# A change to a kernel

A Trainium2 kernel in raw Bass. Each change is traced through the code before it is run; then its result is given, and at the end why.

## The inputs

From the reference program:

~~~python
D_MODEL = 1024
BATCH = 1
SEQ = 512
DEPTH = 1
GRID_W = 64
CTX_LEN = 256
MIX_WIDTH = D_MODEL
POOL_WIDTH = MIX_WIDTH // 2
N_POOL_GROUPS = 4
POOL_GROUP_DIM = POOL_WIDTH // N_POOL_GROUPS
POOL_WINDOWS = (2, 4, 8, 16)
ATTN_WIDTH = MIX_WIDTH - POOL_WIDTH
N_HEADS = 8
HEAD_DIM = ATTN_WIDTH // N_HEADS
NA_KH = 8
NA_KW = 16
NA_QB = 16
NA_KB = 32
NA_NCB = GRID_W // NA_QB
D_FF = 4 * D_MODEL
N_MOD = 6
EPS = 1e-6
N_MEM = 256
MLA_HEADS = 4
QK_NOPE = 128
QK_ROPE = 64
QK_HEAD = QK_NOPE + QK_ROPE
V_HEAD = 128
Q_LORA = 384
KV_LORA = 256
ROPE_THETA = 10000.0
Q_BLOCK = 128
HG_HEADS = 4
HG_DK = 128
HG_DV = 128
HG_CHUNK = 64
MEM_HEADS = 4
MEM_HEAD_DIM = 128
MLA_WIDTH = MLA_HEADS * V_HEAD
HG_KWIDTH = HG_HEADS * HG_DK
HG_WIDTH = HG_HEADS * HG_DV
MEM_WIDTH = MEM_HEADS * MEM_HEAD_DIM
MIX_WIDTH_2 = MLA_WIDTH + HG_WIDTH + MEM_WIDTH
D_FF_2 = -(-8 * D_MODEL // (3 * 256)) * 256
IN_WIDTH = Q_LORA + KV_LORA + QK_ROPE + 2 * HG_KWIDTH + 2 * HG_WIDTH + MEM_WIDTH
def setup_inputs(seed=0):
    out = dict(first_inputs(seed))
    for name, value in second_inputs(seed + 1).items():
        if name != "x":
            out[name + "_2"] = value
    return out
def setup_inputs(seed=0):
    import zlib
    import numpy as np
    out = dict(_drawn_inputs(seed))
    spreads = {}
    factors = {'rpb': 8.0,
     'q_a_norm_2': 3.98,
     'mla_q_norm_2': 4.108,
     'mla_k_norm_2': 4.073,
     'hg_lb_logits_2': 8.0,
     'hg_out_norm_2': 4.307,
     'mem_q_norm_2': 3.57,
     'mla_out_norm_2': 3.622,
     'mem_out_norm_2': 3.83,
     'norm_ffn_2': 2.766}
    for name, (base, spread) in spreads.items():
        noise = np.random.default_rng([zlib.crc32(name.encode()), seed]).standard_normal(out[name].shape)
        drawn = base * np.exp(spread * noise) if base else spread * noise
        out[name] = __import__('jax').numpy.asarray(drawn.astype(out[name].dtype))
    for name, factor in factors.items():
        out[name] = (out[name] * factor).astype(out[name].dtype)
    return out
~~~

## The kernel

This version passes the check below. Parts that the changes do not touch are left out, as marked.

~~~python
import itertools
from collections import namedtuple
import numpy as np
import concourse.bass as bass
from concourse import mybir
F32 = mybir.dt.float32
F32R = mybir.dt.float32r
U8 = mybir.dt.uint8
I32 = mybir.dt.int32
ALU = mybir.AluOpType
ACT = mybir.ActivationFunctionType
AX = mybir.AxisListType.X
EPS = 1e-6
# ... lines 14 to 20 stand in the diff
def _vec_layout():
    at = 0
    for name, n in (("b_mod", 48), ("g_pre_mix", 8), ("g_post_mix", 8), ("g_pre_mlp", 8), ("g_post_mlp", 8),
                    ("pool_scale", 4), ("norm_mix_2", 8), ("norm_mem_2", 8), ("q_a_norm_2", 3),
# ... lines 25 to 32 left out
WIDE = {"w_in": (12, 16), "w_mem_kv_2": (4, 8), "w_in_2": (14, 18), "w_ukv_2": (4, 8)}
HALF = {"w_mlp_out": 16, "w_down_2": 11, "w_out_2": 4}
def plan_weights():
    plan = []
    def tile(name, m, ks, raw=False):
# ... lines 38 to 40 left out
    def group(tiles, ks):
        plan.extend((name, k, m, False) for k in ks for name, m in tiles)
# ... lines 43 to 45 left out
    for sec in range(2, 6):
# ... lines 47 to 54 left out
        tile("w_out", m, range(8))
# ... lines 56 to 61 left out
            tile("w_mlp_in", 16 * half + m, range(8))
# ... lines 63 to 94 left out
def _wide(name, m):
    lo, hi = WIDE.get(name, (0, 0))
    return lo <= m < hi
def _tables():
    place, split, count, final = {}, {}, [], {}
    for at, b in enumerate(PLAN):
# ... lines 101 to 106 left out
    for at, b in enumerate(PLAN):
        here = False
        if b and not b[3] and not (_wide(b[0], b[2]) and (b[2] - WIDE[b[0]][0]) % 4 != 3):
            here = final[b[0], b[2], b[1] // HALF.get(b[0], 32)] == at or (at + 1) % CB == 0 or at + 1 == len(PLAN) or PLAN[at + 1] is None
        n += here
        raised.append(here)
        count.append(n)
    return place, split, count, raised
# ... lines 115 to 123 stand in the diff
    return COUNT[PLACE[name, k, m]]
def chunk_done(i):
    return COUNT[SPLIT_AT[i] * CB + CB - 1]
def number(name, k, m):
    return SPLIT[PLACE[name, k, m] // CB]
# ... lines 129 to 133 left out
        self.engine, self.met = engine, {}
    def wait_ge(self, sem, value):
        if value > self.met.get(sem.name, 0):
            self.engine.wait_ge(sem, value)
            self.met[sem.name] = value
# ... lines 139 to 162 left out
ADD_V = before(x=4, c=7, m=7, h3=7)
ADD_G = before(y=7, f=7, lat=3, om=3, x2=10)
HI = before(first=16, mix=8, hm=8, h2=8, b=32, h3=8, lat=5, ml=4, h4=8, fb=22)
MULT = before(hc=8, h2=8)
FULL = before(first=16, hm=8, h2=8)
# ... lines 168 to 184 left out
NEAR, MEM0, LAT0, MEM1, LAT1 = 16, 32, 48, 16, 32
# ... lines 186 to 197 left out
KS = (0, 64, 192, 256)
def _banks():
    of, n = {}, 0
    def turn(*tiles):
        nonlocal n
        for t in tiles:
            of[t] = n % 7
            n += 1
# ... lines 206 to 214 stand in the diff
    turn(*(("w_in_2", m) for m in (10, 11, 12, 13, 6, 7, 8, 9)), *(("vt", i) for i in range(4)))
    n = 0
    beside = [("w_in_2", m) for m in BESIDE] + [("rope", 2)] + [("w_uq_2", m) for m in (4, 5, 0, 1)]
    beside += [("rope", 0), ("w_uq_2", 2), ("rope", 1), ("w_uq_2", 3)]
    beside += [("w_ukv_2", m) for m in range(4)] + [("vl", 0), ("vl", 1), ("part", 0), ("part", 1), ("vl", 2), ("vl", 3)]
# ... lines 220 to 223 left out
    for half in range(2):
        for m in range(11):
            turn(("w_gate_2", 11 * half + m), ("w_up_2", 11 * half + m))
        turn(*(("w_down_2", 8 * half + m) for m in range(8)))
    return of
BANK = _banks()
def build(nc, xt, xn, ctxt, memt, pos, wall, vec, cst, invc, hmask, rpbw, poolw, out):
# ... lines 231 to 237 stand in the diff
        return nc.alloc_sbuf_tensor_at(name, shape, dt, offset=base + offset)
    xT = at("xT", 0, [128, 8, 512])
    hH = at("hH", 16 * K, [128, 8, 512], F32R)
    hL = at("hL", 32 * K, [128, 8, 512], F32R)
    raw = [at("raw", (48 + 4 * i) * K, [128, CB * 128]) for i in range(NRAW)]
    wH = [at("wH", (64 + 4 * i) * K, [128, CB * 128], F32R) for i in range(NHL)]
    wL = [at("wL", (76 + 4 * i) * K, [128, CB * 128], F32R) for i in range(NHL)]
    tm = [at("tmp", (88 + 2 * i) * K, [128, 512]) for i in range(4)]
    rs = [at("rs", (96 + 2 * i) * K, [128, 512]) for i in range(2)]
    acc = [at("acc", (100 + 2 * i) * K, [128, 512]) for i in range(2)]
# ... lines 248 to 250 left out
    ones = at("ones", t0 + 5312, [128, 128])
    mod = at("mod", t0 + 5824, [128, 48, 2])
    coef = at("coef", t0 + 6208, [128, 5, 8])
# ... lines 254 to 256 left out
    R = t0 + 6656
    macc = [at("macc", R + (88 + 4 * i) * K, [128, 1024]) for i in range(2)]
# ... lines 259 to 263 left out
    vE = at("vE", R + 16 * K, [128, 4, 512])
    xc = vE[:, :, :].rearrange("p a (b t) -> p (a b) t", t=256)
    qT = at("qT", R + 24 * K, [128, 4, 512])
    kT = at("kT", R + 32 * K, [128, 4, 512])
    kcT = at("kcT", R + 40 * K, [128, 4, 256])
    vO = at("vO", R + 44 * K, [128, 3, 512])
    vC = at("vC", R + 50 * K, [128, 2, 512])
# ... lines 271 to 277 stand in the diff
    xsq = at("xsq", R, [128, 8, 512])
    pa = [at("pa", Q + 2112 * i, [128, 528]) for i in range(2)]
    icn = at("icn", Q + 4224, [128, 4, 512])
    pw = at("pw", Q + 4224 + 8 * K, [128, 4, 128])
    bra = [at("bra", Q + 2880 * i, [128, 720]) for i in range(2)]
# ... lines 283 to 289 left out
    xm = at("xm", R + 24 * K, [128, 8, 256])
    hmH = at("hmH", R + 32 * K, [128, 8, 256], F32R)
    hmL = at("hmL", R + 40 * K, [128, 8, 256], F32R)
# ... lines 293 to 296 left out
    Z = R + 30 * K
# ... lines 298 to 300 left out
    hm = at("hm", Z + 32 * K, [128, 8, 128], U8)
# ... lines 302 to 329 left out
    banks = nc.alloc_psum_tensor("bank", [128, 8, 512], F32)
    bank = [banks[:, i, :] for i in range(8)]
    STAT = bank[7]
# ... lines 333 to 335 left out
    def vcs(name):
        p, n = VEC[name]
        return vecs[:, p:p + n]
# ... lines 339 to 361 left out
    def tensor_program():
        pe = Queue(nc.tensor)
        matmul, transpose = nc.tensor.matmul, nc.tensor.transpose
        freed = [None] * 8
        def claim(b):
            if freed[b]:
                pe.wait_ge(*freed[b])
            return bank[b]
        def weights(name, k, m, width=1):
# ... lines 371 to 373 left out
            lo, hi = p % CB * 128, (p % CB + width) * 128
# ... lines 375 to 379 left out
        def tile(name, m, ks, outs, part=None):
            for n, k in enumerate(ks):
                if part is not None and n not in part:
                    continue
                w_h, w_l, raise_ = weights(name, k, m)
                for o, x in outs:
                    x_h, x_l, sem, value = x(k)
                    pe.wait_ge(sem, value)
# ... lines 388 to 398 stand in the diff
                        mm.then_inc(s.product, 1)
                    if beside is not None:
                        beside(k, m)
        def rows(name, m0, ks, tokens, outs, beside=None):
            for n, k in enumerate(ks):
                w_h, w_l, raise_ = weights(name, k, m0, 4)
                for x, o in zip(tokens, outs):
# ... lines 406 to 409 left out
                    mm = matmul(o, x_l, w_h, start=False, stop=n == len(ks) - 1)
                if raise_:
                    mm.then_inc(s.product, 1)
                if beside is not None:
                    beside(k)
        def statistic(name, parts, n=512):
            o = claim(7)
            for i, (sq, lo, hi) in enumerate(parts):
                mm = matmul(o[:, 0:n], ones[lo:hi, :], sq, start=i == 0, stop=i == len(parts) - 1)
            mm.then_inc(s.summed, 1)
            freed[7] = s.root, logged(name)
        def scores(a, i, parts):
            o = claim(a.sc(i))
            for lhsT, rhs, c0, c1, first, last in parts:
                mm = matmul(o[:, c0:c1], lhsT, rhs, start=first, stop=last)
            mm.then_inc(s.scores, 1)
            freed[a.sc(i)] = s.expd, a.base + i + 1
        def turn(a, i):
            o = claim(a.pt(i))
            pe.wait_ge(s.scaled, a.base + i + 1)
            for c in range(0, a.w(i), 128):
                mm = transpose(o[:, c:c + 128], a.P[i % 3][:, c:c + 128], ident)
            mm.then_inc(s.turned, 1)
            freed[a.pt(i)] = s.turned_sb, a.base + i + 1
        def weigh(a, i, o, values):
            pe.wait_ge(s.turned_sb, a.base + i + 1)
            for n, v in enumerate(values):
                mm = matmul(o, v, a.PT[i % 2][:, 128 * n:128 * n + 128], start=n == 0, stop=n == len(values) - 1)
            mm.then_inc(s.weighed, 1)
        def first_rows(p):
            quarter, half = divmod(p, 2)
            place = ROW_PLACE[p]
            pe.wait_ge(row_in[place], 16 * row_turn(p))
            pe.wait_ge(s.silu_c, 1)
            pe.wait_ge(s.mod_row, quarter)
            for i in range(4):
                mm = matmul(bank[6][32 * i:32 * i + 32, :], cond[:, 4 * half + i, :],
                            rows_[place][:, i // 2, 512 * (i % 2):512 * (i % 2) + 512], start=half == 0, stop=half == 1)
            mm.then_inc(s.mod_mm, 1)
        def first_columns(quarter):
            o = claim(7)
            pe.wait_ge(s.sel, 3)
            pe.wait_ge(s.mod_row, quarter + 1)
            for j in range(4):
                mm = matmul(o[:, 2 * j:2 * j + 2], mrow[quarter % 2][:, 128 * j:128 * j + 128], sel[:, 2, :], start=True,
# ... lines 455 to 467 stand in the diff
            pe.wait_ge(s.add_v, ADD_V.x + j // 2 + 1)
            mm = matmul(o, ones[:, :], xsq[:, j, :], start=j == 0, stop=j == 6)
        mm.then_inc(s.summed, 1)
        freed[7] = s.root, logged("x")
# ... lines 472 to 477 left out
        freed[6] = s.mod_row, 4
        def X1(k):
# ... lines 480 to 482 left out
        def other_quarters(k, m):
# ... lines 484 to 487 left out
            if (k, m) in ((0, 5), (2, 5), (3, 5)):
                first_columns(1 + (0, 2, 3).index(k))
            if (k, m) == (3, 0):
# ... lines 491 to 497 stand in the diff
            if m >= 6:
                tile("w_in", m, range(8), [(claim(BANK["w_in", m]), X1)])
            freed[BANK["w_in", m]] = s.q, m - 3
# ... lines 501 to 515 left out
        def first_scores(k):
            if k == 6:
                near_scores(0)
        def value_rows_of_first():
# ... lines 520 to 526 stand in the diff
            pe.wait_ge(s.q, p + 1)
            pe.wait_ge(s.k, 2 * p + 2)
            outs = [claim(b), claim(b + 1)]
            q_ = [qT[64 * e:64 * e + 64, p, 128 * nb:128 * nb + 128] for e in range(2)]
            for e in range(2):
                matmul(outs[e][:, 0:256], q_[e], kT[64 * e:64 * e + 64, p, ks:ks + 256], start=True, stop=True)
            for e in range(2):
                matmul(outs[e][:, 256:512], q_[e], kcT[64 * e:64 * e + 64, p, :], start=True, stop=True
                       ).then_inc(s.scores, 1)
                freed[b + e] = s.expd, 2 * i + e + 1
        def near_turn(i):
            for e in range(2):
                o = claim(2 + e)
                pe.wait_ge(s.scaled, 2 * i + e + 1)
                for c in range(0, 512, 128):
                    mm = transpose(o[:, c:c + 128], P1[i % 3][:, e, c:c + 128], ident)
                mm.then_inc(s.turned, 1)
                freed[2 + e] = s.turned_sb, 2 * i + e + 1
        def near_values(i):
            p, nb = divmod(i, 4)
            ks, b = KS[nb], near_sum(i)
            if nb == 0:
                claim(b)
            pe.wait_ge(s.v_a, 3)
            pe.wait_ge(s.v_v, 3)
            if ks % 128:
                pe.wait_ge(s.vo_in, 96)
            pe.wait_ge(s.turned_sb, 2 * i + 2)
            local = [(vE, ks // 128 + n) if ks % 128 == 0 else (vO, (ks - 64) // 128 + n) for n in range(2)]
            for n, (v, row) in enumerate(local + [(vC, 0), (vC, 1)]):
                for e in range(2):
                    h = 2 * p + e
                    mm = matmul(bank[b][64 * e:64 * e + 64, 128 * nb:128 * nb + 128], v[:, row, 64 * h:64 * h + 64],
                                PT1[i % 2][:, e, 128 * n:128 * n + 128], start=n == 0, stop=n == 3)
                    if n == 3:
                        mm.then_inc(s.weighed, 1)
# ... lines 563 to 592 stand in the diff
            if (k, m) == (1, 3):
# ... lines 594 to 600 stand in the diff
        sums = claim(7)
        def residual_sums(k):
            pe.wait_ge(s.sq, SQ.xt + k + 1)
            matmul(sums, ones[:, :], tm[2 + k % 2][:, :], start=k == 0, stop=k == 7).then_inc(s.xt_sum, 1)
        rows("w_mem_kv_2", 4, range(8), tokens(hmH, hmL, XM, 2), outs, residual_sums)
        freed[7] = s.root, logged("pre_mlp")
        for i in range(2):
            freed[BANK["mem_v", i]] = s.v_mem, i + 1
        def X2(k):
            return hH[:, k, :], hL[:, k, :], s.rest_g if k % 2 else s.rest_v, REST.h2 + k // 2 + 1
# ... lines 611 to 617 stand in the diff
            for m in ms:
                tile("w_mlp_in", m, range(8), [(claim(BANK["w_mlp_in", m]), X2)])
                freed[BANK["w_mlp_in", m]] = s.relu, m + 1
            def XB(k):
                return bH[:, k % 16, :], bL[:, k % 16, :], s.lo, LO.b + k + 1
            for m in range(8):
# ... lines 624 to 626 left out
                if half == 0 and m < 4:
                    pe.wait_ge(s.mk_sq, m + 1)
                    statistic(f"mk{m}", [(tm[3][:, 0:256], 0, 128)], 256)
        pe.wait_ge(s.add_g, ADD_G.f + 7)
        statistic("post_mlp", [(acc[0][:, :], 0, 128)])
# ... lines 632 to 638 stand in the diff
            b = BANK["w_in_2", 6 + h]
            tile("w_in_2", 6 + h, range(8), [(claim(b), X3)])
            freed[b] = s.q_raw, h + 1
            if h == 0:
                pe.wait_ge(s.add_v, ADD_V.h3 + 7)
# ... lines 644 to 650 left out
        def recurrence(which):
            ee, aa, px = EE[which], AA[which], PX[which]
            for n, h in enumerate((which, which + 2)):
                mm0, cp0, g0, v0, a0 = 11 * n, 8 * n, 10 * n, 5 * n, 3 * n
                def level(j, lhs, rhs):
                    b = next(ring)
                    o = claim(b)
                    for c in range(4):
                        d = slice(128 * c, 128 * c + 128)
                        mm = matmul(o[:, d], lhs[:, d], rhs[:, d], start=True, stop=True)
                    mm.then_inc(r_mm[which], 1)
# ... lines 662 to 678 left out
                for c in range(3):
                    mm = transpose(o[:, 128 * c:128 * c + 128], ek[:, 128 * c:128 * c + 128], ident)
                mm.then_inc(r_mm[which], 1)
# ... lines 682 to 688 left out
                for c in range(3):
                    d = slice(128 * c, 128 * c + 128)
                    mm = matmul(o[:, d], ek[:, d], vt[:, c, 128 * h:128 * h + 128], start=True, stop=True)
# ... lines 692 to 698 left out
                for c in range(4):
                    d = slice(128 * c, 128 * c + 128)
                    mm = matmul(o[:, d], vt[:, c, 128 * h:128 * h + 128], aa[:, d], start=True, stop=c == 0)
                    if c:
                        mm = matmul(o[:, d], px[:, 0, 128 * (c - 1):128 * c], eq[:, d], start=False, stop=True)
# ... lines 704 to 731 left out
        def value_rows(n):
            outs = [claim(BANK["vl", 2 * n + i]) for i in range(2)]
            for k in range(2):
# ... lines 735 to 737 left out
                for i, o in enumerate(outs):
                    t = slice(256 * n + 128 * i, 256 * n + 128 * i + 128)
                    mm = products(o, x_h[:, t], x_l[:, t], w_h, w_l, k == 0, k == 1)
# ... lines 741 to 751 left out
        def dense(d):
# ... lines 753 to 770 left out
            elif d < 30:
                j = d - 28
                if j == 0:
                    o = claim(7)
                    pe.wait_ge(s.root, rooted("lk"))
                    for i in range(4):
                        mm = matmul(o[:, i:i + 1], rs[0][0:1, 128 * i:128 * i + 128], ones[0:1, 0:1], start=True,
# ... lines 778 to 857 left out
        for m in range(8):
            tile("w_out_2", m, range(4), [(claim(BANK["w_out_2", m]), MM)])
            freed[BANK["w_out_2", m]] = s.x2_s, m + 1
            if m == 0:
                pe.wait_ge(s.add_g, ADD_G.x2 + 3)
                statistic("ol", [(acc[0][:, :], 0, 128)])
        def X4(k):
            return gH[:, k, :], gL[:, k, :], s.lo, LO.h4 + k + 1
        for half in range(2):
# ... lines 867 to 873 stand in the diff
                    freed[BANK[name, m]] = (s.ga if name == "w_gate_2" else s.gu), m + 1
                ms = ms[2:]
            for m in ms:
                tile("w_gate_2", m, range(8), [(claim(BANK["w_gate_2", m]), X4)])
# ... lines 878 to 886 left out
    def scalar_program():
# ... lines 888 to 891 left out
        def ahead(name, k, m, chunks=NHL):
            nonlocal split_n
            while split_n < reach(name, k, m, chunks):
                i = split_n
                c = SPLIT_AT[i]
                n = sum(b is not None for b in PLAN[c * CB:c * CB + CB]) * 128
                act.wait_ge(raw_in[i % NRAW], 16 * (i // NRAW + 1))
                if i >= NHL:
                    act.wait_ge(s.product, chunk_done(i - NHL))
                activation(wH[i % NHL][:, 0:n], raw[i % NRAW][:, 0:n], ACT.Copy).then_inc(s.w_hi, 1)
                split_n += 1
# ... lines 903 to 905 left out
        def copy(dst, src, sem, scale=None):
            if scale is None:
                activation(dst, src, ACT.Copy).then_inc(sem, 1)
            else:
                activation(dst, src, ACT.Copy, scale=scale).then_inc(sem, 1)
        def root(name, features, dst, n=512, from_=None):
            if from_ is None:
                act.wait_ge(s.summed, summed(name))
            else:
                act.wait_ge(*from_)
            activation(dst[:, 0:n], STAT[:, 0:n], ACT.Ln, bias=eps[:, 0:1], scale=1.0 / features).then_inc(s.root, 1)
            act.wait_ge(s.root, logged(name))
            activation(dst[:, 0:n], dst[:, 0:n], ACT.Exp, scale=-0.5).then_inc(s.root, 1)
# ... lines 919 to 1012 left out
        def near_turned(i):
            act.wait_ge(s.weighed, max(0, 2 * i - 2))
            for e in range(2):
                act.wait_ge(s.turned, 2 * i + e + 1)
                copy(PT1[i % 2][:, e, :], bank[2 + e], s.turned_sb)
        def near_out(i):
            p, nb = divmod(i, 4)
            if nb == 3:
                act.wait_ge(s.weighed, 2 * i + 2)
                activation(hH[:, 4 + p, :].rearrange("p (r c) -> p c r", c=64),
                           bank[near_sum(i)].rearrange("p (c r) -> p c r", r=8), ACT.Copy).then_inc(s.hi, 1)
        act.wait_ge(s.mod_acc, 24)
# ... lines 1025 to 1037 stand in the diff
                g = i // 2
                act.wait_ge(s.pool_y, g + 1)
                copy(hH[:, g, :], up[:, g, 0:512], s.hi)
# ... lines 1041 to 1047 stand in the diff
            if m == 0:
                act.wait_ge(s.summed, summed("x"))
                square(acc[0][:, :], b, s.y_sq)
            else:
                t = 2 + m % 2
# ... lines 1053 to 1060 stand in the diff
                act.wait_ge(s.summed, summed("ctx"))
                square(acc[1][:, 0:256], xm[:, 0, :], s.m_sq)
            else:
                t = 2 + j % 2
# ... lines 1065 to 1077 stand in the diff
            if k == 2:
                root("mix", 1024, rs[1])
        for k in range(8):
            ahead("w_mem_kv_2", k, 4)
# ... lines 1082 to 1084 left out
            act.wait_ge(s.add_v, ADD_V.m + 7)
            act.wait_ge(s.add_g, ADD_G.y + 7)
            square(tm[t][:, :], xT[:, k, :], s.sq)
            held[t] = s.xt_sum, k + 1
            if k % 2:
                m = k // 2
                act.wait_ge(s.product, done("w_mem_kv_2", 7, m))
                copy(kM[:, m, :], bank[BANK["w_mem_kv_2", m]][:, 0:256], s.k_mem)
        act.wait_ge(s.full, FULL.hm + 8)
        root("pre_mlp", 1024, rs[0], from_=(s.xt_sum, 8))
        act.wait_ge(s.product, done("w_out", 7, 7))
        for j in range(8):
            act.wait_ge(s.mult, MULT.h2 + j + 1)
            activation(hH[:, j, :], tm[j % 2][:, :], ACT.Identity, bias=mod[:, 24 + j, 0:1],
                       scale=coef[:, 3, j:j + 1]).then_inc(s.hi, 1)
        act.wait_ge(s.product, done("w_mem_kv_2", 7, 7))
        for i in range(2):
            copy(vM[:, i, :], bank[BANK["mem_v", i]], s.v_mem)
        def hidden(m):
            act.wait_ge(s.product, done("w_mlp_in", 7, m))
            act.wait_ge(s.lo, LO.b + max(0, m - 2))
            if m < 3:
                act.wait_ge(s.rest_g, REST.h2 + 4)
# ... lines 1108 to 1110 left out
            activation(t, bank[BANK["w_mlp_in", m]], ACT.Relu).then_inc(s.relu, 1)
# ... lines 1112 to 1431 left out
    def vector_program():
        dve = Queue(nc.vector)
        tt, ts, stt = nc.vector.tensor_tensor, nc.vector.tensor_scalar, nc.vector.scalar_tensor_tensor
        late_n = 0
        def rest(low, src, high, sem):
            tt(low, src, high.bitcast(F32), ALU.subtract).then_inc(sem, 1)
        def late_rows(n):
            nonlocal late_n
            for _ in range(n):
                (sec, k), pair = divmod(late_n, 8), FIRST + late_n // 2
                place = ROW_PLACE[pair]
                w, sums = rows_[place][:, late_n % 2, :], macc[sec % 2][:, :]
                dve.wait_ge(row_in[place], 16 * row_turn(pair))
                dve.wait_ge(s.silu_c, 2)
                ck = cc[:, 2 * k:2 * k + 1]
                if k == 0:
                    dve.wait_ge(s.mod_sum, max(0, sec - 1))
                    ts(sums, w, ck, None, ALU.mult).then_inc(s.mod_acc, 1)
                else:
# ... lines 1451 to 1459 stand in the diff
                s.biased, 1)
        def normalize(a, i):
            g, w, sm = a.base + i, a.w(i), small[i % 6]
# ... lines 1463 to 1466 left out
        nc.vector.memset(ones[:, :], 1.0).then_inc(s.ones, 1)
        nc.vector.memset(eps[:, :], EPS).then_inc(s.ones, 1)
        nc.vector.memset(cond[:, :, :], 0.0).then_inc(s.ones, 1)
        for j in range(0, 8, 2):
            dve.wait_ge(s.sq, SQ.x + j + 2)
            tt(xsq[:, j, :], xsq[:, j, :], xsq[:, j + 1, :], ALU.add).then_inc(s.add_v, 1)
        dve.wait_ge(s.ident_in, 16)
        for i in range(2):
            tt(sel[:, i, :], ident[:, 64 * i:64 * i + 2], ident[:, 64 * i + 32:64 * i + 34], ALU.add).then_inc(s.sel, 1)
        dve.wait_ge(s.sel, 2)
        tt(sel[:, 2, :], sel[:, 0, :], sel[:, 1, :], ALU.add).then_inc(s.sel, 1)
# ... lines 1478 to 1482 left out
        def first_coefficients(quarter):
            f0 = 2 * quarter
            dve.wait_ge(s.mod_col, quarter + 1)
            tt(view(mod[:, f0, :], 0, [[16, 2], [2, 2], [1, 2]]),
               STAT[:, 0:8].rearrange("p (s j c) -> p s j c", j=2, c=2),
               view(vcs("b_mod"), f0, [[8, 2], [1, 2], [0, 2]]), ALU.add).then_inc(s.mod_ab, 1)
            dve.wait_ge(s.mod_ab, quarter + 1)
            stt(out=view(coef[:, 0, f0:f0 + 2], 0, [[8, 2], [1, 2]]),
                in0=view(mod[:, 8 + f0, :], 0, [[1, 2], [2, 2]]), scalar=1.0,
                in1=view(vcs("g_pre_mix"), f0, [[0, 2], [1, 2]]), op0=ALU.add, op1=ALU.mult).then_inc(s.coef_a, 1)
        def scaled(j):
            tt(xq[:, j, :], xq[:, j, :], rs[0][:, :], ALU.mult).then_inc(s.x_scaled, 1)
        def first_norm(quarter):
# ... lines 1496 to 1498 left out
            for i in range(2):
                j = 2 * quarter + i
                dve.wait_ge(s.rest_g if i else s.rest_v, REST.first + n)
                ts(tm[i][:, :], xq[:, j, :], coef[:, 0, j:j + 1], mod[:, j, 0:1], ALU.mult, ALU.add).then_inc(s.full, 1)
# ... lines 1503 to 1550 left out
        def window(g):
# ... lines 1552 to 1556 left out
            while step < w:
                o = pa[i % 2][:, 0:length - step]
                dve.wait_ge(s.pooled, n)
                tt(o, src[:, 0:length - step], src[:, step:length], ALU.add).then_inc(s.pooled, 1)
# ... lines 1561 to 1576 left out
        def near_top(i):
            p, nb = divmod(i, 4)
            o = banks[:, near_bank(i):near_bank(i) + 2, :]
            dve.wait_ge(s.scores, 2 * i + 2)
            dve.wait_ge(s.bias, 6 * p + 6)
            tt(o[:, :, 0:256], o[:, :, 0:256], bms[p % 2][:, :, (0, 1, 1, 2)[nb], :], ALU.add).then_inc(s.biased, 1)
            dve.wait_ge(s.biased, i + 1)
            nc.vector.tensor_reduce(small[i % 6][:, 0:2], o, AX, ALU.max, negate=True).then_inc(s.top, 1)
        def near_normalize(i):
            sm = small[i % 6]
            dve.wait_ge(s.expd, 2 * i + 2)
            nc.vector.reciprocal(sm[:, 4:6], sm[:, 2:4]).then_inc(s.recip, 1)
            dve.wait_ge(s.recip, i + 1)
            for e in range(2):
                ts(P1[i % 3][:, e, :], P1[i % 3][:, e, :], sm[:, 4 + e:5 + e], None, ALU.mult).then_inc(s.scaled, 1)
        def near_low(p):
            dve.wait_ge(s.hi, HI.mix + MIXED[4 + p])
            rest(hL[:, 4 + p, :].rearrange("p (r c) -> p c r", c=64),
# ... lines 1595 to 1625 stand in the diff
                if j >= 2:
                    dve.wait_ge(s.rest_g if j % 2 else s.rest_v, REST.hm + j // 2)
                stt(out=tm[j % 2][:, 0:256], in0=xm[:, j, :], scalar=vc("norm_mem_2", j), in1=rs[0][:, 0:256],
                    op0=ALU.mult, op1=ALU.mult).then_inc(s.full, 1)
            if j and j % 2:
# ... lines 1631 to 1636 stand in the diff
        for j in range(8):
            dve.wait_ge(s.y, j + 1)
            stt(out=y[:, j, :], in0=y[:, j, :], scalar=coef[:, 2, j:j + 1], in1=rs[1][:, :], op0=ALU.mult,
                op1=ALU.mult).then_inc(s.post, 1)
            dve.wait_ge(s.post, 2 * j + 1)
            tt(xT[:, j, :], xT[:, j, :], y[:, j, :], ALU.add).then_inc(s.post, 1)
        dve.wait_ge(s.root, rooted("pre_mlp"))
        dve.wait_ge(s.rest_g, REST.hm + 4)
        for j in range(9):
            if j < 8:
                if j >= 2:
                    dve.wait_ge(s.rest_g if j % 2 else s.rest_v, REST.h2 + j // 2)
                tt(tm[j % 2][:, :], xT[:, j, :], rs[0][:, :], ALU.mult).then_inc(s.mult, 1)
            if j:
                i = j - 1
                t = tm[i % 2][:, :]
                dve.wait_ge(s.hi, HI.h2 + i + 1)
                dve.wait_ge(s.mult, MULT.h2 + i + 1)
                ts(t, t, coef[:, 3, i:i + 1], mod[:, 24 + i, 0:1], ALU.mult, ALU.add).then_inc(s.full, 1)
                if i % 2 == 0:
                    dve.wait_ge(s.full, FULL.h2 + i + 1)
                    rest(hL[:, i, :], t, hH[:, i, :], s.rest_v)
        def angles():
# ... lines 1660 to 1667 left out
            dve.wait_ge(s.mod_sum, 4)
# ... lines 1669 to 1671 left out
            ts(nn, ang, 1.0 / TWO_PI, MAGIC, ALU.mult, ALU.add).then_inc(s.angle, 1)
            dve.wait_ge(s.angle, 2)
            ts(nn, nn, MAGIC, None, ALU.subtract).then_inc(s.angle, 1)
            for n, c in enumerate((C1, C2, C3)):
                dve.wait_ge(s.angle, 3 + n)
                stt(out=ang, in0=nn, scalar=-c, in1=ang, op0=ALU.mult, op1=ALU.add).then_inc(s.angle, 1)
            dve.wait_ge(s.angle, 6)
            ts(nn, ang, TWO_PI / 4, None, ALU.add).then_inc(s.angle, 1)
# ... lines 1680 to 1993 left out
    def gpsimd_program():
        pool = Queue(nc.gpsimd)
        tt = nc.gpsimd.tensor_tensor
        split_n = 0
        def ahead(name, k, m, chunks=NHL):
            nonlocal split_n
            while split_n < reach(name, k, m, chunks):
                i = split_n
                c = SPLIT_AT[i]
                n = sum(b is not None for b in PLAN[c * CB:c * CB + CB]) * 128
                pool.wait_ge(s.w_hi, i + 1)
                tt(wL[i % NHL][:, 0:n], raw[i % NRAW][:, 0:n], wH[i % NHL][:, 0:n].bitcast(F32),
                   ALU.subtract).then_inc(s.w_lo, 1)
                split_n += 1
        def rest(low, src, high, sem):
            tt(low, src, high.bitcast(F32), ALU.subtract).then_inc(sem, 1)
        def add_squares(sums, j, there, first):
            pool.wait_ge(there, first + j + 1)
            tt(sums, sums, tm[2 + j % 2][:, :], ALU.add).then_inc(s.add_g, 1)
        def first_rest(which, j):
            low, high = (hL[:, j, :], hH[:, j, :]) if which == "x" else (hcL[:, j, :], hcH[:, j, :])
            n = normed(which, j)
            pool.wait_ge(s.full, FULL.first + 2 * n + 2)
            pool.wait_ge(s.hi, HI.first + 2 * n + 2)
# ... lines 2018 to 2031 left out
        pool.wait_ge(s.hi, HI.first + 2 * n + 2)
        pool.wait_ge(s.full, FULL.first + 2 * n + 2)
# ... lines 2034 to 2042 left out
        def bias(h):
            pool.wait_ge(bias_in[h % 2], 16 * (h // 2 + 1))
            pool.wait_ge(s.cst_in, 16)
            if h >= 4:
                pool.wait_ge(s.biased, 4 * (h // 2 - 1))
            for n, j0 in enumerate((16, 8, 0)):
                src = bra[h % 2][:, :].rearrange("p (j f) -> p j f", f=15)[:, 16 - j0:48 - j0, 0:8][:, ::-1, ::-1]
                tt(bms[h // 2 % 2][:, h % 2, n, :].rearrange("p (j f) -> p j f", f=8), src,
                   cs[:, O_NA + 256 * n:O_NA + 256 * n + 256].rearrange("p (j f) -> p j f", f=8),
                   ALU.add).then_inc(s.bias, 1)
        pool.wait_ge(s.pool_mm, 4)
        bias(0)
# ... lines 2055 to 2082 stand in the diff
            ahead("w_mem_kv_2", k, 4)
        for j in (1, 3, 5, 7):
            pool.wait_ge(s.full, FULL.h2 + j + 1)
            pool.wait_ge(s.hi, HI.h2 + j + 1)
            rest(hL[:, j, :], tm[1][:, :], hH[:, j, :], s.rest_g)
        for half in range(2):
# ... lines 2089 to 2092 left out
            for m in range(8):
                for k in range(16 * half, 16 * half + 16):
                    ahead("w_mlp_out", k, m)
                if half and m:
                    if m > 1:
                        pool.wait_ge(s.add_g, ADD_G.f + m - 1)
                    add_squares(acc[0][:, :], m, s.sq, SQ.f)
        for j in range(8):
            if j % 2:
                pool.wait_ge(s.post2, j + 1)
                tt(xT[:, j, :], xT[:, j, :], y[:, j, :], ALU.add).then_inc(s.add2_g, 1)
# ... lines 2104 to 2229 left out
    def sync_program():
        sp = Queue(nc.sync)
        def bias_load(h):
            if h >= 2:
                sp.wait_ge(s.bias, 3 * (h - 1))
            nc.sync.dma_start(bra[h % 2][:, :], rpbw[h]).then_inc(bias_in[h % 2], 16)
        def rows_load(*pairs):
            for p in pairs:
# ... lines 2238 to 2240 left out
                elif q is not None:
                    sp.wait_ge(s.mod_acc, 2 * (q - FIRST) + 2)
                nc.sync.dma_start(rows_[ROW_PLACE[p]][:, :, :], wall[2 * p:2 * p + 2].rearrange("c p n -> p c n")
                                  ).then_inc(row_in[ROW_PLACE[p]], 16)
# ... lines 2245 to 2260 left out
        first_v, first_out = number("w_in", 0, 12), number("w_out", 0, 0)
        first_f = number("w_in_2", 0, 10)
        for i in range(5, len(SPLIT)):
            if i == first_v + NRAW:
                sp.wait_ge(s.pool_mm, 4)
# ... lines 2266 to 2279 stand in the diff
                sp.wait_ge(s.mod_acc, 24)
                nc.sync.dma_start(xT[:, :, :], xn).then_inc(s.xn_in, 16)
            if i == first_out + NRAW + NHL:
                sp.wait_ge(s.weighed, 32)
                rows_load(20, 21, 22, 23)
            if i == first_f + NRAW:
                sp.wait_ge(s.lo, LO.b + 32)
                for n in range(2):
                    nc.sync.dma_start(tm[n][:, :], hmask[:, 4 * n:4 * n + 4, :].rearrange("p l t -> p (l t)")
                                      ).then_inc(row_in[n], 16)
# ... lines 2290 to 2350 left out
    mats.update(w_in_2=w2, w_uq_2=uq, w_ukv_2=ukv)
# ... lines 2352 to 2392 left out
~~~

## The check

Each version is built for the chip and then run in the instruction-level simulator with its race detector on. The run must end, and the outputs must be finite and agree with the reference within bounds. A version can fail by a data race, a semaphore race, a deadlock, NaN or inf, wrong values, a read of memory that it has not written, or a refusal by the build. The simulator fills memory that was never written with NaN and refuses most reads of bytes that still belong to an earlier tile. The race detector takes semaphore waits and drains, with what follows from them, as order. Queue order serves between TensorE's matmuls and transposes, except in the row-tile case below; on another engine it does not order a compute instruction's write after an earlier compute instruction's read, whatever the distance. It also counts as data races, when nothing orders them, two engines on one PSUM bank and 32-partition quadrant, reads included; two matmuls from different row tiles of one tiling mode into one bank and quadrant; and two Pool instructions in which different Q7 cores both read or both write the same 16 partitions, the cores being counted from each operand's start partition. A wait on an engine's compute instruction covers its earlier compute instructions. Most reads of SBUF or PSUM bytes last written under another tensor's name are refused, padding included.

## Change 1, to the kernel above

~~~diff
--- before.py
+++ after.py
@@ -14,7 +14,7 @@
 NEG = -1e30
 NRAW = 4
 NHL = 3
-NROW = 4
+NROW = 5
 CB = 8
 BESIDE = (22, 23, 24, 25, 0, 1, 2, 3, 4, 5, 18, 19, 20, 21)
 VEC = {}
@@ -115,9 +115,9 @@
 PLACE, SPLIT, COUNT, RAISED = _tables()
 SPLIT_AT = list(SPLIT)
 FIRST, PAIRS = 8, 24
-ROW_PLACE = [p % NROW if p < 20 else 2 + p % 2 for p in range(PAIRS)]
+ROW_PLACE = [p % 4 if p < 20 else (2, 4)[p % 2] for p in range(PAIRS)]
 def row_turn(p):
-    return ROW_PLACE[:p + 1].count(ROW_PLACE[p])
+    return sum(min(q, 3) == min(ROW_PLACE[p], 3) for q in ROW_PLACE[:p + 1])
 def row_ahead(p):
     return max((q for q in range(p) if ROW_PLACE[q] == ROW_PLACE[p]), default=None)
 def done(name, k, m):
@@ -206,9 +206,10 @@
     turn(*(("w_in", m) for m in range(8)))
     for m in range(8, 12):
         turn(("w_in", m), ("ctx", m), ("pool", m - 8))
-    n = 0
-    turn(*(("w_out", m) for m in range(8)))
-    turn(*(("w_mem_kv_2", m) for m in range(4)), ("mem_v", 0), ("mem_v", 1))
+    of.update((("w_out", m), b) for m, b in enumerate((6, 0, 4, 5, 1, 2, 3, 6)))
+    of.update((("w_mem_kv_2", m), b) for m, b in enumerate((0, 4, 5, 1)))
+    of.update((("mem_v", i), 2 + i) for i in range(2))
+    n = 4
     for half in range(2):
         turn(*(("w_mlp_in", 16 * half + m) for m in range(16)))
         turn(*(("w_mlp_out", 8 * half + m) for m in range(8)))
@@ -231,7 +232,7 @@
     s = Signals(*[nc.alloc_semaphore(f"s_{n}") for n in SIGNALS])
     raw_in = (s.raw0, s.raw1, s.raw2, s.raw3)
     bias_in = (s.bias0_in, s.bias1_in)
-    row_in = (s.rows0, s.rows1, s.rows2, s.rows3)
+    row_in = (s.rows0, s.rows1, s.rows2, s.rows3, s.rows3)
     K = 1024
     base = 16512
     def at(name, offset, shape, dt=F32):
@@ -271,7 +272,7 @@
     up = at("up", R + 54 * K, [128, 4, 528])
     Q = R + 54 * K + 8448
     xq = at("xq", Q, [128, 8, 512])
-    rows_ = [at("rows", at_, [128, 2, CB * 128]) for at_ in (0, 8 * K, Q + 18176, R + 46 * K)]
+    rows_ = [at("rows", at_, [128, 2, CB * 128]) for at_ in (0, 8 * K, Q + 18176, R + 46 * K, R)]
     mrow = [at("mrow", R + (24 + 2 * i) * K, [128, 512]) for i in range(2)]
     cond = at("cond", R + 28 * K, [128, 8, 32])
     sel = at("sel", R + 29 * K, [128, 3, 2])
@@ -388,11 +389,12 @@
                     mm = products(o, w_h, w_l, x_h, x_l, n == 0, n == len(ks) - 1)
                 if raise_:
                     mm.then_inc(s.product, 1)
-        def group(tiles, ks, x, outs, beside=None):
+        def group(tiles, ks, x, beside=None, width=512):
             for n, k in enumerate(ks):
                 x_h, x_l, sem, value = x(k)
                 pe.wait_ge(sem, value)
-                for (name, m), o in zip(tiles, outs):
+                for name, m in tiles:
+                    o = (bank[BANK[name, m]] if n else claim(BANK[name, m]))[:, 0:width]
                     w_h, w_l, raise_ = weights(name, k, m)
                     mm = products(o, w_h, w_l, x_h, x_l, n == 0, n == len(ks) - 1)
                     if raise_:
@@ -455,13 +457,15 @@
                             stop=True)
             mm.then_inc(s.mod_col, 1)
             freed[7] = s.mod_ab, quarter + 1
-        def late_columns(sec):
+        def late_columns(*secs):
             o = claim(7)
-            pe.wait_ge(s.mod_acc, 8 * (sec - 1))
-            for j in range(8):
-                mm = matmul(o[:, j:j + 1], macc[sec % 2][:, 128 * j:128 * j + 128], ones[:, 0:1], start=True, stop=True)
-            mm.then_inc(s.mod_sum, 1)
-            freed[7] = s.mod_late, sec - 1
+            for i, sec in enumerate(secs):
+                pe.wait_ge(s.mod_acc, 8 * (sec - 1))
+                for j in range(8):
+                    mm = matmul(o[:, 8 * i + j:8 * i + j + 1], macc[sec % 2][:, 128 * j:128 * j + 128], ones[:, 0:1],
+                                start=True, stop=True)
+                mm.then_inc(s.mod_sum, 1)
+            freed[7] = s.mod_late, secs[-1] - 1
         pe.wait_ge(s.ones, 3)
         o = claim(7)
         for j in range(0, 8, 2):
@@ -491,7 +495,7 @@
                 pe.wait_ge(s.add_v, ADD_V.c + 7)
                 statistic("ctx", [(acc[1][:, 0:256], 0, 128)], 256)
         first = [("w_in", m) for m in range(6)]
-        group(first, range(8), X1, [claim(BANK[t]) for t in first], other_quarters)
+        group(first, range(8), X1, other_quarters)
         for m in range(4):
             freed[BANK["w_in", m]] = s.u, m + 1
         for m in range(4, 8):
@@ -520,7 +524,7 @@
             outs = [claim(i) for i in range(6)]
             rows("w_in", 12, range(8), tokens(hH, hL, X1, 4) + tokens(hcH, hcL, XC, 2), outs, first_scores)
             for i in range(6):
-                freed[i] = (s.v_a if i % 2 else s.v_v), (2, 2, 3, 3, 1, 1)[i]
+                freed[i] = (s.v_a if i % 2 else s.v_v), (3, 3, 2, 2, 1, 1)[i]
         def near_scores(i):
             p, nb = divmod(i, 4)
             ks, b = KS[nb], near_bank(i)
@@ -563,30 +567,39 @@
             if nb == 3:
                 freed[b] = s.attended, p + 1
         value_rows_of_first()
-        for i in range(NEAR + 3):
-            if 0 < i < NEAR:
-                near_scores(i)
-            if 0 <= i - 2 < NEAR:
-                near_turn(i - 2)
-            if 0 <= i - 3 < NEAR:
+        near_scores(1)
+        near_turn(0)
+        near_scores(2)
+        near_values(0)
+        for i in range(3, NEAR):
+            near_scores(i)
+            near_turn(i - 2)
+            if i > 3:
                 near_values(i - 3)
         def MX(k):
             return hH[:, k, :], hL[:, k, :], *((s.mix, k + 1) if k < 4 else (s.attended, k - 3))
-        def late_sums(k, m):
-            if k < 2 and m == 3:
-                late_columns(3 + k)
-        group([("w_out", m) for m in range(4)], range(8), MX, [claim(BANK["w_out", m]) for m in range(4)],
-              late_sums)
+        def drain(k, m):
+            if (k, m) == (0, 1):
+                near_turn(NEAR - 2)
+                near_values(NEAR - 3)
+            if (k, m) == (0, 3):
+                near_turn(NEAR - 1)
+                near_values(NEAR - 2)
+            if (k, m) == (1, 3):
+                near_values(NEAR - 1)
+            if (k, m) == (2, 1):
+                late_columns(3, 4)
+            if (k, m) == (5, 3):
+                pe.wait_ge(s.add_v, ADD_V.m + 7)
+                statistic("mem", [(acc[1][:, 0:256], 0, 128)], 256)
+        group([("w_out", m) for m in range(4)], range(8), MX, drain)
         for m in range(4):
             freed[BANK["w_out", m]] = s.y_sq, m + 1
         for m in range(4, 8):
             tile("w_out", m, range(8), [(claim(BANK["w_out", m]), MX)])
             freed[BANK["w_out", m]] = s.y_sq, m + 1
-            if m == 4:
+            if m == 6:
                 late_columns(5)
-            if m == 5:
-                pe.wait_ge(s.add_v, ADD_V.m + 7)
-                statistic("mem", [(acc[1][:, 0:256], 0, 128)], 256)
         def XM(k):
             return hmH[:, k, :], hmL[:, k, :], s.rest_g if k % 2 else s.rest_v, REST.hm + k // 2 + 1
         def mixer_statistic(k, m):
@@ -594,7 +607,7 @@
                 pe.wait_ge(s.add_g, ADD_G.y + 7)
                 statistic("mix", [(acc[0][:, :], 0, 128)])
         kv = [("w_mem_kv_2", m) for m in range(4)]
-        group(kv, range(8), XM, [claim(BANK[t])[:, 0:256] for t in kv], mixer_statistic)
+        group(kv, range(8), XM, mixer_statistic, 256)
         for m in range(4):
             freed[BANK["w_mem_kv_2", m]] = s.k_mem, m + 1
         outs = [claim(BANK["mem_v", i]) for i in range(2)]
@@ -611,7 +624,7 @@
         for half in range(2):
             ms = [16 * half + m for m in range(16)]
             if half == 0:
-                group([("w_mlp_in", m) for m in ms[:4]], range(8), X2, [claim(BANK["w_mlp_in", m]) for m in ms[:4]])
+                group([("w_mlp_in", m) for m in ms[:4]], range(8), X2)
                 for m in ms[:4]:
                     freed[BANK["w_mlp_in", m]] = s.relu, m + 1
                 ms = ms[4:]
@@ -632,7 +645,7 @@
         def X3(k):
             return hH[:, k, :], hL[:, k, :], s.lo, LO.h3 + k + 1
         fs = [("w_in_2", m) for m in (10, 11, 12, 13)]
-        group(fs, range(8), X3, [claim(BANK[t]) for t in fs])
+        group(fs, range(8), X3)
         for h in range(4):
             freed[BANK[fs[h]]] = s.f_raw, h + 1
         for h in range(4):
@@ -867,7 +880,7 @@
             ms = [11 * half + m for m in range(11)]
             if half == 0:
                 tiles = [("w_gate_2", 0), ("w_up_2", 0), ("w_gate_2", 1), ("w_up_2", 1)]
-                group(tiles, range(8), X4, [claim(BANK[t]) for t in tiles])
+                group(tiles, range(8), X4)
                 pe.wait_ge(s.add_g, ADD_G.x2 + 10)
                 statistic("ffn", [(acc[1][:, :], 0, 128)])
                 for name, m in tiles:
@@ -1025,13 +1038,15 @@
         near_exponent(0)
         act.wait_ge(s.product, done("w_in", 7, 15))
         copy(vC[:, 1, :], bank[5], s.v_a)
+        copy(vE[:, 3, :], bank[3], s.v_a)
         copy(vE[:, 1, :], bank[1], s.v_a)
-        copy(vE[:, 3, :], bank[3], s.v_a)
         for i in range(NEAR + 3):
+            if i == 1:
+                near_turned(0)
+            if 0 < i - 2 < NEAR:
+                near_turned(i - 2)
             if 0 < i < NEAR:
                 near_exponent(i)
-            if 0 <= i - 2 < NEAR:
-                near_turned(i - 2)
             if 0 <= i - 3 < NEAR:
                 near_out(i - 3)
             if i % 2 == 1 and i < 8:
@@ -1041,7 +1056,6 @@
             if i in (5, 9, 13):
                 ahead("w_out", (i - 5) // 4, 0, 1)
         def mixer_tile(m):
-            ahead("w_out", 7, m)
             act.wait_ge(s.product, done("w_out", 7, m))
             b = bank[BANK["w_out", m]]
             copy(y[:, m, :], b, s.y)
@@ -1053,8 +1067,6 @@
                 room(t)
                 square(tm[t][:, :], b, s.y_sq)
                 held[t] = s.add_g, ADD_G.y + m
-        for m in range(4):
-            mixer_tile(m)
         act.wait_ge(s.mem_in, 16)
         for j in range(8):
             if j == 0:
@@ -1065,13 +1077,13 @@
                 room(t)
                 square(tm[t][:, 0:256], xm[:, j, :], s.m_sq)
                 held[t] = s.add_v, ADD_V.m + j
-        for m in range(4, 8):
+        ahead("w_out", 7, 0, 1)
+        root("mem", 1024, rs[0], 256)
+        for j in range(8):
+            act.wait_ge(s.full, FULL.hm + j + 1)
+            copy(hmH[:, j, :], tm[j % 2][:, 0:256], s.hi)
+        for m in range(8):
             ahead("w_out", 7, m)
-            if m == 5:
-                root("mem", 1024, rs[0], 256)
-                for j in range(8):
-                    act.wait_ge(s.full, FULL.hm + j + 1)
-                    copy(hmH[:, j, :], tm[j % 2][:, 0:256], s.hi)
             mixer_tile(m)
         for k in range(0, 8, 2):
             ahead("w_mem_kv_2", k, 0)
@@ -1451,9 +1463,9 @@
                     dve.wait_ge(s.mod_acc, late_n)
                     stt(out=sums, in0=w, scalar=ck, in1=sums, op0=ALU.mult, op1=ALU.add).then_inc(s.mod_acc, 1)
                 late_n += 1
-        def late_vector(sec):
-            dve.wait_ge(s.mod_sum, sec - 1)
-            tt(mod[:, 8 * sec:8 * sec + 8, 0], STAT[:, 0:8], vcs("b_mod")[:, 8 * sec:8 * sec + 8],
+        def late_vector(sec, at_=0, last=None):
+            dve.wait_ge(s.mod_sum, (last or sec) - 1)
+            tt(mod[:, 8 * sec:8 * sec + 8, 0], STAT[:, at_:at_ + 8], vcs("b_mod")[:, 8 * sec:8 * sec + 8],
                ALU.add).then_inc(s.mod_late, 1)
         def top(a, i):
             nc.vector.tensor_reduce(small[i % 6][:, 0:1], bank[a.sc(i)][:, 0:a.w(i)], AX, ALU.max, negate=True).then_inc(
@@ -1595,31 +1607,26 @@
                  bank[near_sum(4 * p)].rearrange("p (c r) -> p c r", r=8),
                  hH[:, 4 + p, :].rearrange("p (r c) -> p c r", c=64), s.attended)
         near_top(0)
+        near_normalize(0)
         dve.wait_ge(s.product, done("w_in", 7, 15))
         dve.wait_ge(s.mod_acc, 24)
         nc.vector.tensor_copy(vC[:, 0, :], bank[4]).then_inc(s.v_v, 1)
+        nc.vector.tensor_copy(vE[:, 2, :], bank[2]).then_inc(s.v_v, 1)
         nc.vector.tensor_copy(vE[:, 0, :], bank[0]).then_inc(s.v_v, 1)
-        nc.vector.tensor_copy(vE[:, 2, :], bank[2]).then_inc(s.v_v, 1)
-        for i in range(NEAR + 3):
-            if 0 < i < NEAR:
+        for i in range(1, NEAR + 4):
+            if i < NEAR:
                 near_top(i)
-            if 0 <= i - 1 < NEAR:
+            if 0 < i - 1 < NEAR:
                 near_normalize(i - 1)
-            if i > 2 and i % 4 == 2:
+            if i % 4 == 3 and i > 3:
                 near_low(i // 4 - 1)
-        late_vector(3)
-        late_vector(4)
-        late_rows(8)
-        dve.wait_ge(s.mod_late, 3)
-        tt(coef[:, 2, :], mod[:, 16:24, 0], vcs("g_post_mix"), ALU.mult).then_inc(s.coef_b, 1)
-        stt(out=coef[:, 3, :], in0=mod[:, 32:40, 0], scalar=1.0, in1=vcs("g_pre_mlp"), op0=ALU.add,
-            op1=ALU.mult).then_inc(s.coef_b, 1)
         for j in range(1, 8):
             dve.wait_ge(s.m_sq, j + 1)
             if j > 1:
                 dve.wait_ge(s.add_v, ADD_V.m + j - 1)
             tt(acc[1][:, 0:256], acc[1][:, 0:256], tm[2 + j % 2][:, 0:256], ALU.add).then_inc(s.add_v, 1)
-        late_vector(5)
+        late_vector(3, 0, 4)
+        late_vector(4, 8)
         dve.wait_ge(s.root, rooted("mem"))
         for j in range(9):
             if j < 8:
@@ -1631,6 +1638,12 @@
                 dve.wait_ge(s.hi, HI.hm + j)
                 dve.wait_ge(s.full, FULL.hm + j)
                 rest(hmL[:, j - 1, :], tm[0][:, 0:256], hmH[:, j - 1, :], s.rest_v)
+        late_rows(8)
+        dve.wait_ge(s.mod_late, 3)
+        tt(coef[:, 2, :], mod[:, 16:24, 0], vcs("g_post_mix"), ALU.mult).then_inc(s.coef_b, 1)
+        stt(out=coef[:, 3, :], in0=mod[:, 32:40, 0], scalar=1.0, in1=vcs("g_pre_mlp"), op0=ALU.add,
+            op1=ALU.mult).then_inc(s.coef_b, 1)
+        late_vector(5)
         dve.wait_ge(s.root, rooted("mix"))
         dve.wait_ge(s.coef_b, 2)
         dve.wait_ge(s.xn_in, 16)
@@ -2055,28 +2068,31 @@
         bias(1)
         for k in range(8):
             ahead("w_in", k, 12)
+        bias(2)
+        bias(3)
         for i in range(NEAR + 3):
             if i % 2 == 1 and i < 8:
                 g = i // 2
                 pool.wait_ge(s.hi, HI.mix + MIXED[g])
                 rest(hL[:, g, :], up[:, g, 0:512], hH[:, g, :], s.mix)
-            if i % 4 == 1 and i < 12:
+            if i in (5, 9):
                 bias(i // 2 + 2)
                 bias(i // 2 + 3)
+            if i == NEAR:
+                pool.wait_ge(s.scores, 2 * NEAR)
+                nc.gpsimd.dma_start(xm[:, :, :], memt).then_inc(s.mem_in, 16)
             if i in (5, 9, 13):
                 ahead("w_out", (i - 5) // 4, 0, 1)
-        pool.wait_ge(s.weighed, 32)
-        nc.gpsimd.dma_start(xm[:, :, :], memt).then_inc(s.mem_in, 16)
-        ahead("w_out", 7, 3)
-        for m in range(1, 8):
+        ahead("w_out", 7, 0, 1)
+        for j in (1, 3, 5, 7):
+            pool.wait_ge(s.hi, HI.hm + j + 1)
+            rest(hmL[:, j, :], tm[1][:, 0:256], hmH[:, j, :], s.rest_g)
+        for m in range(8):
             ahead("w_out", 7, m)
-            if m == 5:
-                for j in (1, 3, 5, 7):
-                    pool.wait_ge(s.hi, HI.hm + j + 1)
-                    rest(hmL[:, j, :], tm[1][:, 0:256], hmH[:, j, :], s.rest_g)
-            if m > 1:
-                pool.wait_ge(s.add_g, ADD_G.y + m - 1)
-            add_squares(acc[0][:, :], m, s.y_sq, 0)
+            if m:
+                if m > 1:
+                    pool.wait_ge(s.add_g, ADD_G.y + m - 1)
+                add_squares(acc[0][:, :], m, s.y_sq, 0)
         for k in range(8):
             ahead("w_mem_kv_2", k, 0)
         for k in range(8):
@@ -2266,14 +2282,14 @@
                 bias_load(0)
                 bias_load(1)
             if i == first_out + 2:
+                bias_load(2)
+                bias_load(3)
                 sp.wait_ge(s.v_a, 3)
                 sp.wait_ge(s.v_v, 3)
                 for n in range(3):
                     for h in range(2):
                         nc.sync.dma_start(vO[64 * h:64 * h + 64, n, :],
                                           vE[64 - 64 * h:128 - 64 * h, n + h, :]).then_inc(s.vo_in, 16)
-                bias_load(2)
-                bias_load(3)
             if i == first_out + NRAW:
                 for h in range(4, 8):
                     bias_load(h)
~~~

### Trace

1. Hunks in order.
- `NROW = 5`; `ROW_PLACE` for pairs 20..23 becomes 2,4,2,4; `row_turn` merges places 3 and 4; `row_in[4]` is `s.rows3`; `rows_[4]` sits at `R`.
- Banks: `w_out` 6,0,4,5,1,2,3,6; `w_mem_kv_2` 0,4,5,1; `mem_v` 2,3; `n = 4`.
- `group` claims each bank at its first k; `late_columns` takes several sections.
- `freed` for the value banks becomes (3,3,2,2,1,1); copy orders on ACT and DVE follow.
- PE: attention loop reordered, its tail moved into `drain` beside the `w_out` group; `statistic("mem")` earlier, `late_columns(5)` at m=6.
- ACT: `near_turned` before `near_exponent`; memory squares, `root("mem")` and `hmH` copies before all `mixer_tile`.
- DVE: `near_normalize(0)` early, `near_low` one trip later, `late_rows(8)` and `coef` after the `hm` loop.
- Pool: `bias(2)`, `bias(3)` early; the `xm` DMA waits `s.scores` 32 instead of `s.weighed` 32.
- SP: `bias_load(2)`, `bias_load(3)` before the `vO` DMAs.

2. Row places. Pairs 0..19 give five turns each. Pair 20 has turn 6 on `rows2`, pair 21 turn 6 on `rows3`, pair 22 turn 7, pair 23 turn 7; the waits are 96 and 112. Can two DMAs on `rows3` be in flight together? Pair 23 has q=21 and waits `mod_acc` 2·13+2=28, which follows DVE's wait for 96. Pair 21 has q=None, but `sp.wait_ge(s.mod_acc, 24)` precedes it and covers pair 19. The counts are unambiguous.

3. Bytes of `rows_[4]`: R..R+8K, shared with `xsq` and whatever the omitted lines 259 to 263 place there. The load is behind `sp.wait_ge(s.weighed, 32)`. The old place, R+46K..54K, overlapped `hmL` (R+40K..48K), now written earlier, which the move avoids. The other tenants of R..R+8K are left out.

4. Value banks. ACT copies banks 5,3,1 and DVE 4,2,0, so `v_a`/`v_v` reach 1,2,3 in that order: bank 2 and 3 at 2, banks 0 and 1 at 3, matching `freed`. `near_turn(0)` claims banks 2,3 at value 2; `near_values` still waits for 3.

5. Attention for deadlock. PE: scores 1, turn 0, scores 2, values 0, scores 3, turn 1, scores 4, turn 2, values 1. ACT: i=1 turned 0, exp 1; i=2 exp 2; i=3 turned 1, exp 3; i=4 turned 2, exp 4. `near_turned(2)` waits `weighed` 2 (values 0, issued); `near_turned(3)` waits `weighed` 4 (values 1, issued after turn 2). Turn 1 needs `scaled` 3,4 from `near_normalize(1)` at DVE i=2, after top 2, whose scores are issued. No cycle appears. `P1[i % 3]`: exp 3 follows `near_turned(1)`, whose `turned` wait covers turn 0.

6. Bias. `bias(2)` waits `bias_in[0]` 32; SP's `bias_load(2)` waits `bias` 3, and now stands before the `v_a` wait, so it is not held by attention. At i=5, `bias(4)`, `bias(5)`; at i=9, `bias(6)`, `bias(7)`; the same as before.

7. Tail. `drain` supplies turns 14, 15 and values 13, 14, 15, each once. Turns use banks 2,3; the group holds 6,0,4,5. Values 13..15 add into `near_sum(12)`; `near_bank` and `near_sum` are left out. Lazy claims wait on `expd` or `attended` through `freed`. `w_out` m=4 claims bank 1, m=5,6 banks 2,3 (`turned_sb` 31, 32), m=7 bank 6 (`y_sq` 1). kv banks 0,4,5,1 wait `y_sq` 2,3,4,5; `mem_v` waits 6,7. With `n = 4`, `w_mlp_in` 0 takes bank 4, freed by `k_mem` 2.

8. Weights during the group. ACT calls `ahead` with chunks=1 at i=5, 9, 13, then `ahead("w_out", 7, 0, 1)` after the squares. The group has 32 blocks, four chunks: k 0-1, 2-3, 4-5, 6-7. Are (i−5)//4 = 0,1,2 enough? With chunks=1 the calls name k=0,1,2, reaching only two chunks if `reach` counts from the named block; `reach` is left out. PE at k=4 needs the third chunk. ACT issues it at `ahead("w_out", 7, 0, 1)`, after squares that need `mem_in` and DVE adds; none needs PE beyond (1,3). The fourth chunk reuses slot of chunk one, waiting `product` of k=1, passed. Then `root("mem")` waits the statistic at (5,3), reachable. Pool's `ahead("w_out", 7, 0, 1)` precedes its `hm` waits. No cycle.

9. The `xm` DMA writes R+24K..32K, which is `qT`. `s.scores` 32 is the last score matmul, and MATMULs complete in order, so `qT` reads are done. `hmH` (R+32K..40K) covers `kT`, also done. `hmL` (R+40K..48K) covers `kcT` and `vO` (R+44K..50K), read by values 13 and 14; `hmL` writes follow `rooted("mem")`, whose statistic at (5,3) comes after values 15 on PE. Closed. `Z = R + 30K` tenants are left out.

10. Bank 7. `late_columns(3, 4)` writes columns 0..15; `late_vector(3, 0, 4)` waits `mod_sum` 3, both sections, so DVE does not read during the writes. `start=True` clears bits only; each matmul is a single group. `freed[7]` is `mod_late` 3, awaited by `statistic("mem")`; DVE raises it after the seven adds. `late_columns(5)` at m=6 claims on `logged("mem")` and needs `mod_acc` 32 from `late_rows(8)`, which waits `mod_sum` 3 for `macc[1]`. `statistic("mix")` waits `mod_late` 4.

11. DVE order and `tm[0]`, `tm[1]`. `full` counts and waits in the `hm` loop are unchanged. Pool's `rest(hmL, tm[1], ...)` waits only `s.hi`, whose ACT copy waited `full`; transitive order holds. Who used `tm[0..1]` and `rs[0]` earlier? The first norm and the context norm, long finished through the PE chain.

12. `tm[2..3]` and `acc`. Memory squares now come first; `room(t)` uses `held`, set to `add_v` M+j, then mixer squares wait on it. The first `room` at j=1 rests on earlier `held` entries, left out. `acc[1]` is guarded by `summed("ctx")`. The order of `summed`, `logged`, `rooted` names: mem still precedes mix. The `s.hi` order: hm copies follow the mix copies, matching `HI`.

13. `y` and `near_low`. `near_low(p)` at i=7, 11, 15, 19 covers p=0..3. `near_out(4p+3)` runs at ACT i=4p+6. PE's values(4p+4) claim the sum bank; if that bank were shared with p, values 4 at PE i=7 waits `attended` 1, raised at DVE i=7 after top 7, whose scores precede values 4. Satisfied. `near_values(0)` early claims `near_sum(0)` and waits `v_a`, `v_v` 3.

14. SP. At `first_out+NRAW+NHL` it waits `weighed` 32, blocking later raw loads; values 15 needs only k=0,1 weights, from the first chunk, loaded earlier. ACT's `near_out(15)` at i=18 likewise depends on PE (1,3), needing `mix` 2 and chunk one, split earlier. `MX(4..7)` need `attended`; DVE raises 4 at i=19 before its adds.

15. Weighing. The printed lines show no unsatisfied wait and no unordered access. The riskiest new access is the `xm` DMA over `qT`, closed by `pool.wait_ge(s.scores, 2 * NEAR)`; next is the load into `rows_[4]`, behind `s.weighed` 32, and the early claim of banks 6 and 0, whose safety rests on omitted `near_bank` and `near_sum`. The forecast is a pass.

Verdict before the run: it passes the check (chance of passing: 66 in 100).

### Result

The version passed the check. It also gave the right result on a Trainium2 chip.

## Why change 1 passed

A near version failed with a data race:

~~~text
PsumBankConflict: PSUM bank conflict (core 0): DVE READ(bank) and the earlier PE WRITE(bank) both use PSUM bank 7, partitions 0-31, and nothing orders them: the earlier instruction is PE instruction #962 and engine DVE is only synchronized with PE instructions through #954.
Prior Instruction I-1835 :  PE Matmult out=[dt.float32@bank_set+3599:[[4096, 128], [1, 1]]] in=[dt.float32@ones_72_set:[[128, 128], [1, 1]], dt.float32@macc_83_set+896:[[1024, 128], [1, 128]]] start_tensor_calc=True stop_tensor_calc=True tile_size=(128, 128) tile_position=(0, 0)  update:S[s_mod_sum]++1
[cut]
~~~

From that version to this one:

~~~diff
--- before.py
+++ after.py
@@ -1464,6 +1464,6 @@
                     stt(out=sums, in0=w, scalar=ck, in1=sums, op0=ALU.mult, op1=ALU.add).then_inc(s.mod_acc, 1)
                 late_n += 1
-        def late_vector(sec, at_=0):
-            dve.wait_ge(s.mod_sum, sec - 1)
+        def late_vector(sec, at_=0, last=None):
+            dve.wait_ge(s.mod_sum, (last or sec) - 1)
             tt(mod[:, 8 * sec:8 * sec + 8, 0], STAT[:, at_:at_ + 8], vcs("b_mod")[:, 8 * sec:8 * sec + 8],
                ALU.add).then_inc(s.mod_late, 1)
@@ -1626,5 +1626,5 @@
                 dve.wait_ge(s.add_v, ADD_V.m + j - 1)
             tt(acc[1][:, 0:256], acc[1][:, 0:256], tm[2 + j % 2][:, 0:256], ALU.add).then_inc(s.add_v, 1)
-        late_vector(3)
+        late_vector(3, 0, 4)
         late_vector(4, 8)
         dve.wait_ge(s.root, rooted("mem"))
~~~

The tightest place is PSUM bank 7. `late_columns(3, 4)` claims it once and writes section 3 into columns 0..7 and section 4 into columns 8..15, raising `s.mod_sum` after each section, to 2 and then 3.

The near version's `late_vector(3)` waited for `sec - 1` = 2, so DVE read `STAT[:, 0:8]` while section 4's eight matmuls were unordered. The message fits: DVE is synchronized through #954, the conflicting write is #962, eight later, reads `macc` at +896 = 128·7 and writes `bank` at +3599 = 7·512 + 15, column 15 of bank 7, so it is section 4's last matmul, the one that raises `s_mod_sum`.

The rule comes from the Trainium skill, "PSUM — Partial Sum Buffer": two engines on one bank and quadrant collide even at disjoint columns, with an error status and wrong reads, so the guard goes by bank, not address. The message agrees.

`late_vector(3, 0, 4)` with `dve.wait_ge(s.mod_sum, (last or sec) - 1)` waits for 3, past all sixteen matmuls. The next PE write to the bank, `statistic("mem")`, waits `freed[7] = s.mod_late, secs[-1] - 1` = 3, after both reads.

The original kernel had the same `sec - 1` wait; there each `late_columns` call held one section, and the next call's `claim(7)` waited on `s.mod_late`.

The trace in hindsight. The forecast was right. Step 10 decided it: the wait for `mod_sum` 3 covers both sections; step 15 ranked other accesses above it.

Step 6, "the same as before", is true: the original issued `bias(4)`, `bias(5)` at i=5 and `bias(6)`, `bias(7)` at i=9 too; only `bias(2)`, `bias(3)` moved from i=1. One number in step 10 is false: `late_rows(8)` starts at `late_n` = 24, so `sec` is 3 and `dve.wait_ge(s.mod_sum, max(0, sec - 1))` asks for 2, not 3. That covers section 3's reads of `macc[1]`, and DVE has already waited for 3 in `late_vector(3, 0, 4)`.

Steps 3, 7, 8, 9, 12 and 13 rested on left-out lines: tenants of `R` and `Z`, `near_bank`, `near_sum`, `reach`, `held`. Step 13's "claim the sum bank" case was a guess. The pass settles these for the checker: no race, stale read or deadlock there.

To carry over. When two matmul groups are merged under one claim of a PSUM bank at different columns, check that the first reader waits for the last group's increment, not only its own, and that the bank's release count covers every reader.
